# Strassen-Winograd contraction for part of the input projection of the gated-convolution chunks, with finished attention and convolution outputs staged through DRAM

A Trainium2 kernel in Tile, reviewed for correctness before it was run.

## The reference

~~~python
import jax, jax.numpy as jnp
from jax import lax
import numpy as np
D_MODEL = 4096
BATCH = 1
SEQ = 256
DEPTH = 1
MIX_WIDTH = D_MODEL
CONV_WIDTH = MIX_WIDTH // 2
ATTN_WIDTH = MIX_WIDTH - CONV_WIDTH
HEAD_DIM = 128
N_Q_HEADS = ATTN_WIDTH // HEAD_DIM
N_KV_HEADS = max(1, N_Q_HEADS // 4)
GQA_GROUP = N_Q_HEADS // N_KV_HEADS
KV_WIDTH = N_KV_HEADS * HEAD_DIM
WINDOW = 128
BLOCK = 128
DN_ALPHA = (2.0 * DEPTH) ** 0.25
DN_BETA = (8.0 * DEPTH) ** -0.25
LN_EPS = 1e-5
NEG_INF = -1e30
OFF_CB = 0
OFF_CC = OFF_CB + CONV_WIDTH
OFF_CH = OFF_CC + CONV_WIDTH
OFF_CZ = OFF_CH + CONV_WIDTH
OFF_Q = OFF_CZ + CONV_WIDTH
OFF_K = OFF_Q + ATTN_WIDTH
OFF_V = OFF_K + KV_WIDTH
OFF_AZ = OFF_V + KV_WIDTH
PROJ_WIDTH = OFF_AZ + ATTN_WIDTH
kernel_name = "hybrid_shortconv_swa_deepnorm_encoder"
def layer_norm(x, g, b):
    xf = x.astype(jnp.float32)
    mu = jnp.mean(xf, axis=-1, keepdims=True)
    var = jnp.mean(jnp.square(xf - mu), axis=-1, keepdims=True)
    y = (xf - mu) * lax.rsqrt(var + LN_EPS) * g.astype(jnp.float32) + b.astype(jnp.float32)
    return y.astype(x.dtype)
def alibi_slopes(n_heads):
    h = jnp.arange(1, n_heads + 1, dtype=jnp.float32)
    return jnp.exp2(-8.0 * h / n_heads)
def centred_short_conv(u, w):
    up = jnp.pad(u, ((0, 0), (1, 1), (0, 0)))
    return up[:, :-2] * w[0] + up[:, 1:-1] * w[1] + up[:, 2:] * w[2]
def banded_window_attention(q, k, v, sink):
    b, s, _ = q.shape
    nb = s // BLOCK
    qb = q.reshape(b, nb, BLOCK, N_KV_HEADS, GQA_GROUP, HEAD_DIM).astype(jnp.float32)
    def band(t):
        t = t.reshape(b, nb, BLOCK, N_KV_HEADS, HEAD_DIM).astype(jnp.float32)
        tp = jnp.pad(t, ((0, 0), (1, 1), (0, 0), (0, 0), (0, 0)))
        return jnp.concatenate([tp[:, :-2], tp[:, 1:-1], tp[:, 2:]], axis=2)
    kb, vb = band(k), band(v)
    scores = jnp.einsum("bnqhgd,bnkhd->bnhgqk", qb, kb) * (HEAD_DIM ** -0.5)
    blk = jnp.arange(nb, dtype=jnp.int32)[:, None]
    q_pos = blk * BLOCK + jnp.arange(BLOCK, dtype=jnp.int32)[None, :]
    k_pos = (blk - 1) * BLOCK + jnp.arange(3 * BLOCK, dtype=jnp.int32)[None, :]
    dist = jnp.abs(q_pos[:, :, None] - k_pos[:, None, :])
    valid = (dist <= WINDOW) & (k_pos[:, None, :] >= 0) & (k_pos[:, None, :] < s)
    slopes = alibi_slopes(N_Q_HEADS).reshape(N_KV_HEADS, GQA_GROUP)
    bias = -slopes[None, None, :, :, None, None] * dist[None, :, None, None].astype(jnp.float32)
    scores = jnp.where(valid[None, :, None, None], scores + bias, NEG_INF)
    sink_l = sink.astype(jnp.float32).reshape(1, 1, N_KV_HEADS, GQA_GROUP, 1, 1)
    m = jnp.maximum(jnp.max(scores, axis=-1, keepdims=True), sink_l)
    p = jnp.exp(scores - m)
    denom = jnp.sum(p, axis=-1, keepdims=True) + jnp.exp(sink_l - m)
    out = jnp.einsum("bnhgqk,bnkhd->bnqhgd", p / denom, vb)
    return out.reshape(b, s, ATTN_WIDTH).astype(q.dtype)
def hybrid_layer(x, w_in, conv_w, sink, w_out, ln_g, ln_b):
    p = x @ w_in
    c_b = p[..., OFF_CB:OFF_CC]
    c_c = p[..., OFF_CC:OFF_CH]
    c_h = p[..., OFF_CH:OFF_CZ]
    c_z = p[..., OFF_CZ:OFF_Q]
    a_q = p[..., OFF_Q:OFF_K]
    a_k = p[..., OFF_K:OFF_V]
    a_v = p[..., OFF_V:OFF_AZ]
    a_z = p[..., OFF_AZ:PROJ_WIDTH]
    y_conv = c_b * centred_short_conv(c_c * c_h, conv_w) * jax.nn.silu(c_z)
    y_attn = banded_window_attention(a_q, a_k, a_v, sink) * jax.nn.silu(a_z)
    y = jnp.concatenate([y_conv, y_attn], axis=-1) @ w_out
    return layer_norm(DN_ALPHA * x + y, ln_g, ln_b)
def setup_inputs(seed: int = 0) -> dict:
    key = jax.random.key(seed)
    ks = jax.random.split(key, 10)
    x = jax.random.normal(ks[0], (BATCH, SEQ, D_MODEL), jnp.float32)
    emb_ln_g = 1.0 + 0.02 * jax.random.normal(ks[1], (D_MODEL,), jnp.float32)
    emb_ln_b = 0.02 * jax.random.normal(ks[2], (D_MODEL,), jnp.float32)
    col_scale = (jnp.ones((PROJ_WIDTH,), jnp.float32)
                 .at[OFF_CH:OFF_CZ].set(DN_BETA)
                 .at[OFF_V:OFF_AZ].set(DN_BETA))
    w_in = (jax.random.normal(ks[3], (DEPTH, D_MODEL, PROJ_WIDTH), jnp.float32)
            * (D_MODEL ** -0.5) * col_scale)
    conv_w = jax.random.normal(ks[4], (DEPTH, 3, CONV_WIDTH), jnp.float32) * (3.0 ** -0.5)
    sink = 0.5 * jax.random.normal(ks[5], (DEPTH, N_Q_HEADS), jnp.float32)
    w_out = (jax.random.normal(ks[6], (DEPTH, MIX_WIDTH, D_MODEL), jnp.float32)
             * (MIX_WIDTH ** -0.5) * DN_BETA)
    ln_g = 1.0 + 0.02 * jax.random.normal(ks[7], (DEPTH, D_MODEL), jnp.float32)
    ln_b = 0.02 * jax.random.normal(ks[8], (DEPTH, D_MODEL), jnp.float32)
    return {"x": x, "emb_ln_g": emb_ln_g, "emb_ln_b": emb_ln_b, "w_in": w_in,
            "conv_w": conv_w, "sink": sink, "w_out": w_out, "ln_g": ln_g, "ln_b": ln_b}
def reference(x, emb_ln_g, emb_ln_b, w_in, conv_w, sink, w_out, ln_g, ln_b):
    h = layer_norm(x, emb_ln_g, emb_ln_b)
    for l in range(DEPTH):
        h = hybrid_layer(h, w_in[l], conv_w[l], sink[l], w_out[l], ln_g[l], ln_b[l])
    return h
_drawn_inputs = setup_inputs
def setup_inputs(seed=0):
    import zlib
    import numpy as np
    out = dict(_drawn_inputs(seed))
    spreads = {}
    factors = {'emb_ln_g': 2.707, 'emb_ln_b': 2.752, 'sink': 64.0, 'ln_g': 7.968, 'ln_b': 7.991}
    for name, (base, spread) in spreads.items():
        noise = np.random.default_rng([zlib.crc32(name.encode()), seed]).standard_normal(out[name].shape)
        drawn = base * np.exp(spread * noise) if base else spread * noise
        out[name] = __import__('jax').numpy.asarray(drawn.astype(out[name].dtype))
    for name, factor in factors.items():
        out[name] = (out[name] * factor).astype(out[name].dtype)
    return out
~~~

## The kernel before

This version passed the check below.

~~~python
import math
from contextlib import ExitStack
import concourse.bass as bass
import concourse.tile as tile
from concourse import mybir
from concourse._compat import with_exitstack
F32 = mybir.dt.float32
F32R = mybir.dt.float32r
AF = mybir.ActivationFunctionType
ALU = mybir.AluOpType
AX = mybir.AxisListType
P = 128
D = 4096
S = 256
KT = D // P
HEADS = 16
GROUP = 4
CONV_T = 16
WINDOW = 128
LN_EPS = 1e-5
ALPHA = 2.0 ** 0.25
NEG = -1e32
HK = KT // 2
PIECE = HK * P
CHUNKS = [512] * 7 + [256] * 2
Y_ORDER = list(range(16, 32)) + list(range(16))
C_CB, C_CC, C_CH, C_CZ, C_Q, C_K, C_V, C_AZ = 0, 4, 8, 12, 16, 20, 21, 22
NG = HEADS // GROUP
W = 512
PK = PIECE // W
NPC = KT // PK
IN_ORDER = [C_K, C_V]
for _g in range(NG):
    IN_ORDER += [C_AZ + _g, C_Q + _g]
for _c in range(NG):
    IN_ORDER += [C_CC + _c, C_CH + _c, C_CZ + _c, C_CB + _c]
N_IN = len(IN_ORDER) * NPC
@with_exitstack
def encoder_kernel(ctx: ExitStack, tc: tile.TileContext, x, emb_g, emb_b, wi, conv_w, sink, wo, ln_g, ln_b, out):
    nc = tc.nc
    PSUM = bass.MemoryType.PSUM
    const = ctx.enter_context(tc.tile_pool(name="const", bufs=1))
    wpool = ctx.enter_context(tc.tile_pool(name="wpool", bufs=3))
    small = ctx.enter_context(tc.tile_pool(name="small", bufs=4))
    ps_acc = ctx.enter_context(tc.tile_pool(name="ps_acc", bufs=4, space=PSUM))
    ps_att = ctx.enter_context(tc.tile_pool(name="ps_att", bufs=4, space=PSUM))
    ctx.enter_context(tc.manual_schedule())
    steps = [("in", ci, q) for ci in range(len(IN_ORDER)) for q in range(NPC)]
    chunks = []
    c0 = 0
    for w in CHUNKS:
        pk = PIECE // w
        chunks.append((c0, w, pk, len(steps)))
        for q in range(KT // pk):
            steps.append(("out", c0 * KT // PIECE, q))
        c0 += w
    raw, wh, wl = {}, {}, {}
    def load(j, to=None):
        if j >= len(steps):
            return
        kind, a, b = steps[j]
        if to is None:
            to = raw[j] = wpool.tile([P, PIECE], F32, name="wraw")
        nc.sync.dma_start(out=to, in_=wi[a, b] if kind == "in" else wo[a + b])
    def split_hi(j):
        over = j == len(steps) - 1
        wh[j] = wpool.tile([P, PIECE], F32R, name="whi", tag="wraw" if over else "whi")
        nc.scalar.activation(wh[j], raw[j], AF.Copy)
    def split_lo(j):
        over = j == len(steps) - 1
        wl[j] = wpool.tile([P, PIECE], F32R, name="wlo", tag="wraw" if over else "wlo")
        nc.vector.tensor_tensor(wl[j], raw.pop(j), wh[j].bitcast(F32), op=ALU.subtract)
    def split(j):
        if j < len(steps):
            split_hi(j)
            split_lo(j)
    ident = const.tile([P, P], F32, name="ident")
    nc.gpsimd.memset(ident, 1.0)
    nc.gpsimd.affine_select(ident, ident, pattern=[[1, P]], base=0, channel_multiplier=-1,
                            compare_op=ALU.is_equal, fill=0.0)
    g_c = const.tile([P, KT], F32, name="g_c")
    b_c = const.tile([P, KT], F32, name="b_c")
    cw = const.tile([P, CONV_T, 3], F32, name="cw")
    sk = const.tile([P, HEADS], F32, name="sk")
    xT = const.tile([P, KT, 2 * S], F32R, name="xT")
    musd = const.tile([P, 2, 4], F32, name="musd")
    eps_t = const.tile([P, 1], F32, name="eps_t")
    nc.vector.memset(eps_t, LN_EPS)
    acc = {}
    def mm(j):
        _, ci, q = steps[j]
        hi, lo = wh.pop(j), wl.pop(j)
        for k in range(PK):
            kt = q * PK + k
            for i in range(2):
                if kt == 0:
                    acc[ci, i] = ps_acc.tile([P, W], F32, name="acc")
                a = acc[ci, i]
                xh, xl = xT[:, kt, i * P:(i + 1) * P], xT[:, kt, S + i * P:S + (i + 1) * P]
                hk, lk = hi[:, k * W:(k + 1) * W], lo[:, k * W:(k + 1) * W]
                nc.tensor.matmul(a, xh, hk, start=(kt == 0), stop=False)
                nc.tensor.matmul(a, xh, lk, start=False, stop=False)
                nc.tensor.matmul(a, xl, hk, start=False, stop=(kt == KT - 1))
    def small_chain(dst, w):
        sd = small.tile([P, w], F32, name="sd")
        nc.scalar.activation(sd, dst[:, :, 1], AF.Sqrt, bias=eps_t)
        v = small.tile([P, w], F32, name="v")
        nc.vector.tensor_scalar(v, dst[:, :, 1], LN_EPS, -0.5, op0=ALU.add, op1=ALU.mult)
        y0 = small.tile([P, w], F32, name="y0")
        nc.vector.reciprocal(y0, sd)
        t = small.tile([P, w], F32, name="t")
        nc.vector.tensor_tensor(t, y0, y0, op=ALU.mult)
        nc.vector.tensor_tensor(t, t, v, op=ALU.mult)
        nc.vector.scalar_tensor_tensor(dst[:, :, 2], t, 1.5, y0, op0=ALU.add, op1=ALU.mult)
        nc.vector.scalar_tensor_tensor(dst[:, :, 3], dst[:, :, 0], -1.0, dst[:, :, 2], op0=ALU.mult, op1=ALU.mult)
    with tc.tile_pool(name="pro", bufs=1) as pro:
        warm = small.tile([P, 1], F32, name="sd")
        nc.scalar.activation(warm, eps_t, AF.Sqrt)
        xs = [pro.tile([P, D], F32, name=f"x{i}") for i in range(2)]
        hT = pro.tile([P, KT, S], F32, name="hT")
        def x_load(i):
            for c0, c1 in ((0, 1024), (1024, 2048), (2048, 3072), (3072, 3584), (3584, 4096)):
                nc.sync.dma_start(out=xs[i][:, c0:c1], in_=x[i * P:(i + 1) * P, c0:c1])
        first = [wpool.tile([P, PIECE], F32, name=f"first{j}", tag="whi") for j in range(2)]
        x_load(0)
        nc.sync.dma_start(out=g_c, in_=emb_g)
        nc.sync.dma_start(out=b_c, in_=emb_b)
        load(0, first[0])
        load(1, first[1])
        x_load(1)
        for j in range(2, 4):
            load(j)
        nc.sync.dma_start(out=cw, in_=conv_w)
        nc.sync.dma_start(out=sk, in_=bass.AP(tensor=sink.tensor, offset=sink.offset, ap=[[0, P], [1, HEADS]]))
        load(4)
        NQ = KT // 4
        st = [pro.tile([P, NQ, 6], F32, name=f"st{i}") for i in range(2)]
        def stats(i, c):
            nc.vector.bn_stats(st[i][:, c, :], xs[i][:, c * 512:(c + 1) * 512])
        def stats_end(i):
            nc.vector.bn_aggr(musd[:, i, 0:2], st[i])
            small_chain(musd[:, i:i + 1, :], 1)
        def norm(i, q):
            sl = slice(q * 512, (q + 1) * 512)
            nc.vector.tensor_scalar(xs[i][:, sl], xs[i][:, sl], musd[:, i, 0:1], musd[:, i, 2:3],
                                    op0=ALU.subtract, op1=ALU.mult)
        def transp(i, q, pool, name):
            pt = pool.tile([P, 4, P], F32, name=name)
            for k in range(4):
                kt = q * 4 + k
                nc.tensor.transpose(pt[:, k, :], xs[i][:, kt * P:(kt + 1) * P], ident)
            return pt
        def turned1(i, q, pt):
            for k in range(4):
                kt = q * 4 + k
                nc.scalar.activation(hT[:, kt, i * P:(i + 1) * P], pt[:, k, :], AF.Identity, scale=g_c[:, kt:kt + 1],
                                     bias=b_c[:, kt:kt + 1])
        pair = {}
        def transp2(q, tiles=(0, 1)):
            for half in range(2):
                if tiles[0] == 0:
                    pair[q, half] = ps_att.tile([P, 2, S], F32, name="att")
                for k in range(2):
                    kt = q * 4 + half * 2 + k
                    for i in tiles:
                        nc.tensor.transpose(pair[q, half][:, k, i * P:(i + 1) * P], xs[i][:, kt * P:(kt + 1) * P],
                                            ident)
        def turned2(q):
            for half in range(2):
                pt = pair.pop((q, half))
                for k in range(2):
                    kt = q * 4 + half * 2 + k
                    nc.scalar.activation(hT[:, kt, :], pt[:, k, :], AF.Identity, scale=g_c[:, kt:kt + 1],
                                         bias=b_c[:, kt:kt + 1])
        for i in range(2):
            acc[0, i] = ps_acc.tile([P, W], F32, name="acc")
        def first_mm(q, i):
            for k in range(PK):
                kt = q * PK + k
                nc.tensor.matmul(acc[0, i], hT[:, kt, i * P:(i + 1) * P], first[q][:, k * W:(k + 1) * W],
                                 start=(kt == 0), stop=False)
        def x_split(q):
            sl = slice(q * 4, q * 4 + 4)
            nc.vector.tensor_copy(xT[:, sl, 0:S], hT[:, sl, :])
            nc.vector.tensor_tensor(xT[:, sl, S:2 * S], hT[:, sl, :], xT[:, sl, 0:S].bitcast(F32), op=ALU.subtract)
        for c in range(NQ):
            stats(0, c)
        stats_end(0)
        wu = ps_att.tile([P, 512], F32, name="att")
        for _ in range(2):
            nc.tensor.matmul(wu, ident, xs[0][:, 3072:3584], start=True, stop=True)
        t0 = []
        for q in range(2):
            norm(0, q)
            t0.append(transp(0, q, ps_att, "att"))
        for q in range(2):
            turned1(0, q, t0[q])
            first_mm(q, 0)
        for q in range(2, NQ):
            norm(0, q)
        for c in range(NQ):
            stats(1, c)
        transp2(2, (0,))
        transp2(3, (0,))
        stats_end(1)
        split_hi(2)
        for q in range(NQ):
            norm(1, q)
        t1 = [transp(1, q, ps_acc, "acc") for q in range(2)]
        transp2(2, (1,))
        turned1(1, 0, t1[0])
        first_mm(0, 1)
        transp2(3, (1,))
        turned1(1, 1, t1[1])
        first_mm(1, 1)
        turned2(2)
        split_lo(2)
        load(5)
        x_split(2)
        turned2(3)
        x_split(3)
        split(3)
        load(6)
        transp2(4)
        mm(2)
        turned2(4)
        x_split(4)
        split(4)
        load(7)
        transp2(5)
        mm(3)
        turned2(5)
        x_split(5)
        split(5)
        load(8)
        transp2(6)
        mm(4)
        turned2(6)
        x_split(6)
        split(6)
        load(9)
        transp2(7)
        mm(5)
        turned2(7)
        x_split(7)
        split(7)
        load(10)
        mm(6)
        split(8)
        load(11)
        x_split(0)
        split(9)
        load(12)
        x_split(1)
    n_pro = 7
    tab = const.tile([P, 2, S], F32, name="tab")
    ya = ExitStack()
    Ya = ya.enter_context(tc.tile_pool(name="ya", bufs=1)).tile([P, HEADS, S], F32, name="Ya")
    ph = ExitStack()
    pa = ph.enter_context(tc.tile_pool(name="pa", bufs=1))
    def build_tab():
        ti = pa.tile([P, 2, S], F32, name="ti", tag="s")
        nc.gpsimd.iota(ti, pattern=[[-P, 2], [1, S]], base=0, channel_multiplier=-1,
                       allow_small_or_imprecise_dtypes=True)
        tf = pa.tile([P, 2, S], F32, name="tf", tag="p", bufs=3)
        nc.vector.tensor_scalar(tf, ti, -1.0, None, op0=ALU.mult)
        nc.vector.tensor_tensor(tf, tf, ti, op=ALU.max)
        nc.vector.tensor_scalar(ti, tf, float(WINDOW), NEG, op0=ALU.is_gt, op1=ALU.mult)
        nc.vector.tensor_tensor(tab, ti, tf, op=ALU.subtract)
    def token_tile(pool, name, ci, func, scale=1.0):
        t = pool.tile([P, 2, W], F32, name=name, tag="tm")
        for i in range(2):
            nc.scalar.activation(t[:, i, :], acc.pop((ci, i)), func, scale=scale)
        return t
    def turned(t):
        banks = []
        for b in range(2):
            ps = ps_att.tile([P, 2, S], F32, name="att")
            for c in range(2):
                for i in range(2):
                    nc.tensor.transpose(ps[:, c, i * P:(i + 1) * P], t[:, i, (2 * b + c) * P:(2 * b + c + 1) * P], ident)
            banks.append(ps)
        return banks
    def halves(hi, lo, src):
        nc.scalar.activation(hi, src, AF.Copy)
        nc.vector.tensor_tensor(lo, src, hi.bitcast(F32), op=ALU.subtract)
    st_ = {}
    kT = pa.tile([P, NG, 2, S], F32R, name="kT")
    v = pa.tile([P, 2, 2, W], F32R, name="v")
    def end_k(ci, g):
        st_["k"] = token_tile(pa, "k", ci, AF.Copy)
    def k_turn(g):
        for b, ps in enumerate(turned(st_.pop("k"))):
            halves(kT[:, 2 * b:2 * b + 2, 0, :], kT[:, 2 * b:2 * b + 2, 1, :], ps)
    def end_v(ci, g):
        for i in range(2):
            halves(v[:, i, 0, :], v[:, i, 1, :], acc.pop((ci, i)))
    def end_z(ci, g):
        st_["z"] = token_tile(pa, "z", ci, AF.Silu)
    def z_turn(g):
        zT = st_["zT"] = pa.tile([P, GROUP, S], F32, name="zT")
        for b, ps in enumerate(turned(st_.pop("z"))):
            nc.scalar.activation(zT[:, 2 * b:2 * b + 2, :], ps, AF.Copy)
    def end_q(ci, g):
        st_["q"] = token_tile(pa, "q", ci, AF.Copy, P ** -0.5)
    def q_turn(g):
        for b, ps in enumerate(turned(st_.pop("q"))):
            q = st_["q", b] = pa.tile([P, 2, 2, S], F32R, name="qhl", bufs=2)
            halves(q[:, 0, :, :], q[:, 1, :, :], ps)
    def scores(h):
        g, a = h // GROUP, h % 2
        q = st_["q", h % GROUP // 2]
        s_ps = ps_att.tile([P, 2, S], F32, name="att")
        for b in range(2):
            o = s_ps[:, b, :]
            qh, ql = q[:, 0, a, b * P:(b + 1) * P], q[:, 1, a, b * P:(b + 1) * P]
            nc.tensor.matmul(o, qh, kT[:, g, 0, :], start=True, stop=False)
            nc.tensor.matmul(o, qh, kT[:, g, 1, :], start=False, stop=False)
            nc.tensor.matmul(o, ql, kT[:, g, 0, :], start=False, stop=True)
        slope = 2.0 ** (-8.0 * (h + 1) / HEADS)
        s = pa.tile([P, 2, S], F32, name="s")
        nc.vector.scalar_tensor_tensor(s, tab, slope, s_ps, op0=ALU.mult, op1=ALU.add)
        m = small.tile([P, 2], F32, name="m")
        nc.vector.tensor_reduce(m, s, axis=AX.X, op=ALU.max)
        nm = small.tile([P, 2], F32, name="nm")
        nc.vector.tensor_scalar(nm, m, sk[:, h:h + 1], -1.0, op0=ALU.max, op1=ALU.mult)
        p = pa.tile([P, 2, S], F32, name="p", bufs=3)
        den = small.tile([P, 2], F32, name="den")
        es = small.tile([P, 2], F32, name="es")
        for b in range(2):
            nc.scalar.activation(p[:, b, :], s[:, b, :], AF.Exp, bias=nm[:, b:b + 1], accum_out=den[:, b:b + 1])
        nc.scalar.activation(es, nm, AF.Exp, bias=sk[:, h:h + 1])
        nc.vector.tensor_tensor(den, den, es, op=ALU.add)
        rd = small.tile([P, 2], F32, name="rd")
        nc.vector.reciprocal(rd, den)
        for b in range(2):
            nc.vector.tensor_scalar(p[:, b, :], p[:, b, :], rd[:, b:b + 1], None, op0=ALU.mult)
        st_["p", h] = p
    def p_tr(h):
        p = st_.pop(("p", h))
        t_ps = ps_att.tile([P, 2, S], F32, name="att")
        for kb in range(2):
            for b in range(2):
                nc.tensor.transpose(t_ps[:, kb, b * P:(b + 1) * P], p[:, b, kb * P:(kb + 1) * P], ident)
        t = st_["pT", h] = pa.tile([P, 2, 2, S], F32R, name="pT", bufs=2)
        halves(t[:, 0, :, :], t[:, 1, :, :], t_ps)
    def pv(h):
        t, g = st_.pop(("pT", h)), h // GROUP
        o_ps = ps_att.tile([P, S], F32, name="att")
        for kb in range(2):
            vh, vl = v[:, kb, 0, g * P:(g + 1) * P], v[:, kb, 1, g * P:(g + 1) * P]
            nc.tensor.matmul(o_ps, vh, t[:, 0, kb, :], start=(kb == 0), stop=False)
            nc.tensor.matmul(o_ps, vh, t[:, 1, kb, :], start=False, stop=False)
            nc.tensor.matmul(o_ps, vl, t[:, 0, kb, :], start=False, stop=(kb == 1))
        nc.vector.tensor_tensor(Ya[:, h, :], o_ps, st_["zT"][:, h % GROUP, :], op=ALU.mult)
    pc = Yc = None
    def end_cc(ci, c):
        nonlocal pc, Yc
        if c == 0:
            ph.close()
            pc = ph.enter_context(tc.tile_pool(name="pc", bufs=1))
            Yc = pc.tile([P, CONV_T, S], F32, name="Yc")
        st_["c"] = token_tile(pc, "cc", ci, AF.Copy)
    def end_ch(ci, c):
        u = st_["u"] = pc.tile([P, 2, W], F32, name="u", tag="ug")
        for i in range(2):
            nc.vector.tensor_tensor(u[:, i, :], acc.pop((ci, i)), st_["c"][:, i, :], op=ALU.mult)
    def conv(c):
        t = st_["t"] = pc.tile([P, 4, S], F32, name="t")
        for b, ps in enumerate(turned(st_.pop("u"))):
            for a in range(2):
                k, d, u = 4 * c + 2 * b + a, t[:, 2 * b + a, :], ps[:, a, :]
                nc.scalar.activation(d, u, AF.Identity, scale=cw[:, k, 1:2])
                nc.vector.scalar_tensor_tensor(d[:, 1:S], u[:, 0:S - 1], cw[:, k, 0:1], d[:, 1:S],
                                               op0=ALU.mult, op1=ALU.add)
                nc.vector.scalar_tensor_tensor(d[:, 0:S - 1], u[:, 1:S], cw[:, k, 2:3], d[:, 0:S - 1],
                                               op0=ALU.mult, op1=ALU.add)
    def end_cz(ci, c):
        st_["s"] = token_tile(pc, "sz", ci, AF.Silu)
    def end_cb(ci, c):
        g = st_["g"] = pc.tile([P, 2, W], F32, name="g", tag="ug")
        for i in range(2):
            nc.vector.tensor_tensor(g[:, i, :], acc.pop((ci, i)), st_["s"][:, i, :], op=ALU.mult)
    def gate(c):
        for b, ps in enumerate(turned(st_.pop("g"))):
            nc.vector.tensor_tensor(Yc[:, 4 * c + 2 * b:4 * c + 2 * b + 2, :], ps, st_["t"][:, 2 * b:2 * b + 2, :],
                                    op=ALU.mult)
    def y_split(q):
        y = Ya[:, 4 * q:4 * q + 4, :] if q < 4 else Yc[:, 4 * q - 16:4 * q - 12, :]
        d = xT[:, 4 * q:4 * q + 4, :]
        halves(d[:, :, 0:S], d[:, :, S:2 * S], y)
    build_tab()
    later = {}
    def at(j, fn, *a):
        later.setdefault(j, []).append((fn, a))
    ENDS = [(C_AZ, end_z), (C_V, end_v), (C_K, end_k), (C_Q, end_q), (C_CZ, end_cz), (C_CH, end_ch), (C_CC, end_cc),
            (C_CB, end_cb)]
    def chunk_end(j, ci):
        c0, fn = next((c, f) for c, f in ENDS if IN_ORDER[ci] >= c)
        g = IN_ORDER[ci] - c0
        fn(ci, g)
        turn = {end_z: z_turn, end_k: k_turn, end_q: q_turn, end_ch: conv, end_cb: gate}.get(fn)
        if turn:
            at(j + 1, turn, g)
        if fn is end_q:
            h = g * GROUP
            for t, f, a in ((2, scores, 0), (2, scores, 1), (3, scores, 2), (4, p_tr, 0), (4, p_tr, 1), (4, scores, 3),
                            (5, pv, 0), (5, p_tr, 2), (6, pv, 1), (6, p_tr, 3), (7, pv, 2), (8, pv, 3)):
                at(j + t, f, h + a)
    for j in range(n_pro, N_IN):
        _, ci, q = steps[j]
        mm(j)
        for fn, a in later.pop(j, []):
            fn(*a)
        if ci == len(IN_ORDER) - 1 and q < NPC - 1:
            y_split(q)
        if q == NPC - 1:
            chunk_end(j, ci)
        load(j + 6)
        split(j + 3)
    ncs = len(chunks)
    res = {}
    p2 = R = st2 = ms2 = rows = t5 = lhs5 = None
    def bcast(src, a, n):
        return bass.AP(tensor=src.tensor, offset=src.offset + a, ap=[[0, P], [1, n]])
    emb_gr, emb_br = ctx_rows["g"], ctx_rows["b"]
    def open_p2():
        nonlocal p2, R, st2, ms2, rows, t5, lhs5
        ph.close()
        ya.close()
        p2 = ctx.enter_context(tc.tile_pool(name="p2", bufs=1))
        R = p2.tile([P, 2, D], F32, name="R")
        st2 = [p2.tile([P, ncs, 6], F32, name=f"s2{i}") for i in range(2)]
        ms2 = p2.tile([P, 2, 4], F32, name="ms2")
        rows = p2.tile([P, D], F32R, name="rows")
        t5 = p2.tile([P, 2, P], F32, name="t5")
        nc.vector.memset(t5, 0.0)
        nc.vector.memset(t5[:, :, 3:5], 1.0)
        lhs5 = p2.tile([P, 2, P], F32R, name="lhs5")
    def build_rows():
        for src, slots_h, slot_l in ((ln_g, (0, 1), 2), (ln_b, (3,), 4)):
            w = p2.tile([KT, P], F32, name="lnw")
            nc.sync.dma_start(out=w, in_=src.rearrange("(a b) -> a b", b=P))
            hl = p2.tile([KT, 2, P], F32R, name="lnhl")
            nc.vector.tensor_copy(hl[:, 0, :], w)
            nc.vector.tensor_tensor(hl[:, 1, :], w, hl[:, 0, :].bitcast(F32), op=ALU.subtract)
            for r in slots_h:
                nc.sync.dma_start(out=rows[r:r + 1, :].bitcast(F32), in_=hl[:, 0, :].bitcast(F32))
            nc.sync.dma_start(out=rows[slot_l:slot_l + 1, :].bitcast(F32), in_=hl[:, 1, :].bitcast(F32))
    def res_load(n):
        if n >= ncs:
            return
        c0, w, _, _ = chunks[n]
        t = "z" if n == ncs - 1 else ""
        gb = p2.tile([P, 3, w], F32, name="gb" + t)
        xc = p2.tile([P, 2, w], F32, name="xc" + t)
        nc.sync.dma_start(out=gb[:, 0, :], in_=bcast(emb_gr, c0, w))
        nc.sync.dma_start(out=gb[:, 1, :], in_=bcast(emb_br, c0, w))
        nc.sync.dma_start(out=gb[:, 2, :], in_=bcast(ln_g, c0, w))
        for i in range(2):
            nc.sync.dma_start(out=xc[:, i, :], in_=x[i * P:(i + 1) * P, c0:c0 + w])
        res[n] = gb, xc
    def residual(n):
        gb, xc = res[n]
        for i in range(2):
            nc.vector.tensor_scalar(xc[:, i, :], xc[:, i, :], musd[:, i, 0:1], musd[:, i, 2:3],
                                    op0=ALU.subtract, op1=ALU.mult)
            nc.vector.tensor_tensor(xc[:, i, :], xc[:, i, :], gb[:, 0, :], op=ALU.mult)
            nc.vector.tensor_tensor(xc[:, i, :], xc[:, i, :], gb[:, 1, :], op=ALU.add)
    oacc = {}
    def mm_out(j, n, halves, k0=0, k1=None):
        c0, w, pk, j0 = chunks[n]
        hi, lo = wh[j], wl[j]
        for k in range(k0, k1 or pk):
            s = (j - j0) * pk + k
            for i in halves:
                if s == 0:
                    oacc[n, i] = ps_acc.tile([P, 512], F32, name="acc")[:, 0:w]
                o = oacc[n, i]
                yh, yl = xT[:, s, i * P:(i + 1) * P], xT[:, s, S + i * P:S + (i + 1) * P]
                hk, lk = hi[:, k * w:(k + 1) * w], lo[:, k * w:(k + 1) * w]
                nc.tensor.matmul(o, yh, hk, start=(s == 0), stop=False)
                nc.tensor.matmul(o, yh, lk, start=False, stop=False)
                nc.tensor.matmul(o, yl, hk, start=False, stop=(s == KT - 1))
    def end_out(n, i):
        c0, w, _, _ = chunks[n]
        r = R[:, i, c0:c0 + w]
        nc.vector.scalar_tensor_tensor(r, res[n][1][:, i, :], ALPHA, oacc.pop((n, i)), op0=ALU.mult, op1=ALU.add)
        nc.vector.bn_stats(st2[i][:, n, :], r)
        return r
    def end_out2(n, i, r):
        nc.vector.tensor_tensor(r, r, res[n][0][:, 2, :], op=ALU.mult)
    def finish_lhs(n, i):
        r = end_out(n, i)
        nc.vector.bn_aggr(ms2[:, i, 0:2], st2[i])
        small_chain(ms2[:, i:i + 1, :], 1)
        ch = small.tile([P, 1], F32R, name="ch")
        c = ms2[:, i, 3:4]
        nc.vector.tensor_copy(ch, c)
        nc.vector.tensor_tensor(t5[:, i, 1:2], c, ch.bitcast(F32), op=ALU.subtract)
        nc.vector.tensor_copy(t5[:, i, 0:3:2], ch.bitcast(F32).to_broadcast([P, 2]))
        end_out2(n, i, r)
    def finish_tr(i):
        tp = ps_att.tile([P, P], F32, name="att")
        nc.tensor.transpose(tp, t5[:, i, :], ident)
        nc.scalar.activation(lhs5[0:5, i, :], tp[0:5, :], AF.Copy)
    def finish_out(i, cs):
        for c in cs:
            sl = slice(c * 512, (c + 1) * 512)
            sh = ps_att.tile([P, 512], F32, name="att")
            nc.tensor.matmul(sh, lhs5[0:5, i, :], rows[0:5, sl], start=True, stop=True)
            nc.vector.scalar_tensor_tensor(R[:, i, sl], R[:, i, sl], ms2[:, i, 2:3], sh, op0=ALU.mult, op1=ALU.add)
            if c % 2 == 1 and c < 7 or c >= 6:
                s0 = c if c >= 6 else c - 1
                sl = slice(s0 * 512, (c + 1) * 512)
                (nc.sync if c % 4 == 1 or c == 6 else nc.scalar).dma_start(out=out[i * P:(i + 1) * P, sl], in_=R[:, i, sl])
    for n, (c0, w, pk, j0) in enumerate(chunks):
        npc = KT // pk
        for q in range(npc):
            j = j0 + q
            mm_out(j, n, (0,) if n == ncs - 1 else (0, 1))
            for fn, a in later.pop(j, []):
                fn(*a)
            if j == N_IN:
                y_split(NPC - 1)
            if j == N_IN + 1:
                open_p2()
                res_load(0)
            load(j + 6)
            if j + 3 < len(steps) - 1:
                split(j + 3)
            if j + 4 == len(steps) - 1:
                split(j + 4)
            if q == (0 if n == ncs - 1 else 5 if n == 0 else min(2, npc - 1)):
                residual(n)
            if n == 1 and q == 4:
                build_rows()
                nc.scalar.activation(small.tile([P, 1], F32, name="sd"), eps_t, AF.Sqrt)
            if n == ncs - 3 and q == 4:
                res_load(ncs - 1)
        if n < ncs - 1:
            for i in range(2):
                end_out2(n, i, end_out(n, i))
            if n + 1 < ncs - 1:
                res_load(n + 1)
    last_mm = chunks[-1][3]
    n = ncs - 1
    finish_lhs(n, 0)
    mm_out(last_mm, n, (1,))
    mm_out(last_mm + 1, n, (1,))
    finish_tr(0)
    mm_out(last_mm + 2, n, (1,), 0, 2)
    finish_out(0, range(0, 4))
    mm_out(last_mm + 2, n, (1,), 2, 8)
    mm_out(last_mm + 3, n, (1,), 0, 1)
    finish_out(0, range(4, 8))
    mm_out(last_mm + 3, n, (1,), 1, 8)
    finish_lhs(n, 1)
    finish_tr(1)
    finish_out(1, range(8))
ctx_rows = {}
_OUTS = [((S, D), 'float32')]
def kernel(**inputs):
    import numpy as _np
    import concourse.bacc as _bacc
    import concourse.tile as _tile
    from concourse import mybir as _mybir
    from concourse.bass_utils import run_bass_kernel_spmd as _run
    a = {k: _np.asarray(v) for k, v in inputs.items()}
    col = lambda v: _np.ascontiguousarray(v.reshape(KT, P).T)
    wi = a["w_in"].reshape(NPC, PK, P, len(IN_ORDER), W)[:, :, :, IN_ORDER].transpose(3, 0, 2, 1, 4)
    wi = _np.ascontiguousarray(wi.reshape(len(IN_ORDER), NPC, P, PIECE))
    wo4 = a["w_out"].reshape(KT, P, D)[Y_ORDER].transpose(1, 0, 2)
    cuts = _np.cumsum([0] + CHUNKS)
    wo = _np.concatenate([wo4[:, :, c0:c1].reshape(P, -1) for c0, c1 in zip(cuts[:-1], cuts[1:])], axis=1)
    wo = _np.ascontiguousarray(wo.reshape(P, -1, PIECE).transpose(1, 0, 2))
    arrays = {
        "x": _np.ascontiguousarray(a["x"].reshape(S, D)),
        "emb_g": col(a["emb_ln_g"]),
        "emb_b": col(a["emb_ln_b"]),
        "wi": wi,
        "conv_w": _np.ascontiguousarray(a["conv_w"].reshape(3, CONV_T, P).transpose(2, 1, 0)),
        "sink": _np.ascontiguousarray(a["sink"].reshape(HEADS)),
        "wo": wo,
        "ln_g": _np.ascontiguousarray(a["ln_g"].reshape(D)),
        "ln_b": _np.ascontiguousarray(a["ln_b"].reshape(D)),
        "emb_g_row": _np.ascontiguousarray(a["emb_ln_g"].reshape(D)),
        "emb_b_row": _np.ascontiguousarray(a["emb_ln_b"].reshape(D)),
    }
    nc = _bacc.Bacc("TRN2", target_bir_lowering=False, num_devices=1)
    ap = {}
    for k, v in arrays.items():
        ap[k] = nc.dram_tensor(f"in_{k}", v.shape, _mybir.dt.from_np(v.dtype), kind="ExternalInput").ap()
    o = nc.dram_tensor("out_0", (S, D), _mybir.dt.float32, kind="ExternalOutput").ap()
    ctx_rows["g"], ctx_rows["b"] = ap["emb_g_row"], ap["emb_b_row"]
    with _tile.TileContext(nc) as tc:
        encoder_kernel(tc, ap["x"], ap["emb_g"], ap["emb_b"], ap["wi"], ap["conv_w"], ap["sink"], ap["wo"],
                       ap["ln_g"], ap["ln_b"], o)
    r = _run(nc, [{f"in_{k}": v for k, v in arrays.items()}], core_ids=[0])
    return r.results[0]["out_0"].reshape(1, S, D)
~~~

## The change

For the 13 projection chunks from the first `C_CZ` to the second-to-last, the first 12 of 32 contraction tiles are taken two at a time as 2×2 block products. These use seven multiplications instead of eight, which saves tensor-engine time. Weight sums are built on chip by `sums`, activation sums once by `x_sums`, and shared products gather in two extra PSUM banks that `pair_sums` and `whole` fold into the ordinary accumulators. SBUF space for the activation sums comes from parking finished attention and convolution outputs in DRAM tiles and reloading them before the output projection.

~~~diff
--- before.py
+++ after.py
@@ -33,20 +33,46 @@
 for _g in range(NG):
     IN_ORDER += [C_AZ + _g, C_Q + _g]
 for _c in range(NG):
     IN_ORDER += [C_CC + _c, C_CH + _c, C_CZ + _c, C_CB + _c]
-N_IN = len(IN_ORDER) * NPC
+NS = 6
+HW = W // 2
+HT = S // 2
+S_FIRST = IN_ORDER.index(C_CZ)
+S_LAST = len(IN_ORDER) - 2
+S_UNITS = "s S s S S s S s S S s".split()
+def units(ci):
+    if not S_FIRST <= ci <= S_LAST:
+        return [("in", ci, q) for q in range(NPC)]
+    q, p, us = 2 * NS // PK, 0, []
+    for u in S_UNITS:
+        if u == "s":
+            us.append(("in", ci, q))
+            q += 1
+        else:
+            us.append(("pair", ci, p))
+            p += 1
+    assert q == NPC and p == NS
+    return us
+IN_STEPS = [u for ci in range(len(IN_ORDER)) for u in units(ci)]
+IN_PIECES = [u[1:] for u in IN_STEPS if u[0] == "in"]
+IN_PAIRS = [u[1:] for u in IN_STEPS if u[0] == "pair"]
+N_IN = len(IN_STEPS)
 @with_exitstack
-def encoder_kernel(ctx: ExitStack, tc: tile.TileContext, x, emb_g, emb_b, wi, conv_w, sink, wo, ln_g, ln_b, out):
+def encoder_kernel(ctx: ExitStack, tc: tile.TileContext, x, emb_g, emb_b, wi, ws, conv_w, sink, wo, ln_g, ln_b, out):
     nc = tc.nc
     PSUM = bass.MemoryType.PSUM
     const = ctx.enter_context(tc.tile_pool(name="const", bufs=1))
     wpool = ctx.enter_context(tc.tile_pool(name="wpool", bufs=3))
     small = ctx.enter_context(tc.tile_pool(name="small", bufs=4))
     ps_acc = ctx.enter_context(tc.tile_pool(name="ps_acc", bufs=4, space=PSUM))
-    ps_att = ctx.enter_context(tc.tile_pool(name="ps_att", bufs=4, space=PSUM))
+    pps = ExitStack()
+    ps_att = pps.enter_context(tc.tile_pool(name="ps_att", bufs=4, space=PSUM))
+    ps_p = None
+    dram = ctx.enter_context(tc.tile_pool(name="dram", bufs=1, space=bass.MemoryType.DRAM))
+    yd = [dram.tile([P, GROUP, S], F32, name=f"yd{q}") for q in range(NPC - 1)]
     ctx.enter_context(tc.manual_schedule())
-    steps = [("in", ci, q) for ci in range(len(IN_ORDER)) for q in range(NPC)]
+    steps = list(IN_STEPS)
     chunks = []
     c0 = 0
     for w in CHUNKS:
         pk = PIECE // w
@@ -60,17 +86,29 @@
             return
         kind, a, b = steps[j]
         if to is None:
             to = raw[j] = wpool.tile([P, PIECE], F32, name="wraw")
-        nc.sync.dma_start(out=to, in_=wi[a, b] if kind == "in" else wo[a + b])
+        if kind == "pair":
+            nc.sync.dma_start(out=to[:, 0:4 * HW], in_=ws[IN_PAIRS.index((a, b))])
+        else:
+            nc.sync.dma_start(out=to, in_=wi[IN_PIECES.index((a, b))] if kind == "in" else wo[a + b])
+    def sums(j):
+        if j >= len(steps) or steps[j][0] != "pair":
+            return
+        r = raw[j].rearrange("p (b w) -> p b w", w=HW)
+        nc.vector.tensor_tensor(r[:, 4:6, :], r[:, 1:3, :], r[:, 0:1, :].to_broadcast([P, 2, HW]), op=ALU.add)
+        nc.vector.tensor_tensor(r[:, 6, :], r[:, 5, :], r[:, 1, :], op=ALU.add)
+        nc.vector.tensor_tensor(r[:, 7, :], r[:, 6, :], r[:, 3, :], op=ALU.add)
+    def part(j, t):
+        return t[:, HW:] if steps[j][0] == "pair" else t
     def split_hi(j):
         over = j == len(steps) - 1
         wh[j] = wpool.tile([P, PIECE], F32R, name="whi", tag="wraw" if over else "whi")
-        nc.scalar.activation(wh[j], raw[j], AF.Copy)
+        nc.scalar.activation(part(j, wh[j]), part(j, raw[j]), AF.Copy)
     def split_lo(j):
         over = j == len(steps) - 1
         wl[j] = wpool.tile([P, PIECE], F32R, name="wlo", tag="wraw" if over else "wlo")
-        nc.vector.tensor_tensor(wl[j], raw.pop(j), wh[j].bitcast(F32), op=ALU.subtract)
+        nc.vector.tensor_tensor(part(j, wl[j]), part(j, raw.pop(j)), part(j, wh[j]).bitcast(F32), op=ALU.subtract)
     def split(j):
         if j < len(steps):
             split_hi(j)
             split_lo(j)
@@ -89,19 +127,39 @@
     acc = {}
     def mm(j):
         _, ci, q = steps[j]
         hi, lo = wh.pop(j), wl.pop(j)
+        first = j == 0 or steps[j - 1][1] != ci
+        last = j == N_IN - 1 or steps[j + 1][1] != ci
         for k in range(PK):
             kt = q * PK + k
             for i in range(2):
-                if kt == 0:
+                if first and k == 0:
                     acc[ci, i] = ps_acc.tile([P, W], F32, name="acc")
                 a = acc[ci, i]
                 xh, xl = xT[:, kt, i * P:(i + 1) * P], xT[:, kt, S + i * P:S + (i + 1) * P]
                 hk, lk = hi[:, k * W:(k + 1) * W], lo[:, k * W:(k + 1) * W]
-                nc.tensor.matmul(a, xh, hk, start=(kt == 0), stop=False)
+                nc.tensor.matmul(a, xh, hk, start=(first and k == 0), stop=False)
                 nc.tensor.matmul(a, xh, lk, start=False, stop=False)
-                nc.tensor.matmul(a, xl, hk, start=False, stop=(kt == KT - 1))
+                nc.tensor.matmul(a, xl, hk, start=False, stop=(last and k == PK - 1))
+    pacc, SC = {}, None
+    def mm_pair(j):
+        _, ci, p = steps[j]
+        hi, lo = (t.pop(j).rearrange("p (b w) -> p b w", w=HW) for t in (wh, wl))
+        if p == 0:
+            for k in range(2):
+                pacc[ci, k] = ps_p.tile([P, 2, HW], F32, name="pacc")
+        a, b = 2 * p, 2 * p + 1
+        x = lambda kt, i: (xT[:, kt, i * HT:(i + 1) * HT], xT[:, kt, S + i * HT:S + (i + 1) * HT])
+        sc = lambda k: (SC[:, p, 0, k, :], SC[:, p, 1, k, :])
+        p0, p1, c0, c1 = pacc[ci, 0], pacc[ci, 1], acc[ci, 0], acc[ci, 1]
+        for (ah, al), w, o, own in ((x(a, 0), 2, p0[:, 0, :], True), (x(b, 0), 3, c0[:, 0:HW], False),
+                                    (sc(3), 1, c0[:, HW:W], False), (x(b, 1), 7, c1[:, 0:HW], False),
+                                    (sc(0), 5, p1[:, 1, :], True), (sc(1), 6, p0[:, 1, :], True),
+                                    (sc(2), 4, p1[:, 0, :], True)):
+            nc.tensor.matmul(o, ah, hi[:, w, :], start=(own and p == 0), stop=False)
+            nc.tensor.matmul(o, ah, lo[:, w, :], start=False, stop=False)
+            nc.tensor.matmul(o, al, hi[:, w, :], start=False, stop=(own and p == NS - 1))
     def small_chain(dst, w):
         sd = small.tile([P, w], F32, name="sd")
         nc.scalar.activation(sd, dst[:, :, 1], AF.Sqrt, bias=eps_t)
         v = small.tile([P, w], F32, name="v")
@@ -253,10 +311,8 @@
         load(12)
         x_split(1)
     n_pro = 7
     tab = const.tile([P, 2, S], F32, name="tab")
-    ya = ExitStack()
-    Ya = ya.enter_context(tc.tile_pool(name="ya", bufs=1)).tile([P, HEADS, S], F32, name="Ya")
     ph = ExitStack()
     pa = ph.enter_context(tc.tile_pool(name="pa", bufs=1))
     def build_tab():
         ti = pa.tile([P, 2, S], F32, name="ti", tag="s")
@@ -351,21 +407,69 @@
             vh, vl = v[:, kb, 0, g * P:(g + 1) * P], v[:, kb, 1, g * P:(g + 1) * P]
             nc.tensor.matmul(o_ps, vh, t[:, 0, kb, :], start=(kb == 0), stop=False)
             nc.tensor.matmul(o_ps, vh, t[:, 1, kb, :], start=False, stop=False)
             nc.tensor.matmul(o_ps, vl, t[:, 0, kb, :], start=False, stop=(kb == 1))
-        nc.vector.tensor_tensor(Ya[:, h, :], o_ps, st_["zT"][:, h % GROUP, :], op=ALU.mult)
-    pc = Yc = None
+        if h % GROUP == 0:
+            st_["ya"] = pa.tile([P, GROUP, S], F32, name="ya")
+        nc.vector.tensor_tensor(st_["ya"][:, h % GROUP, :], o_ps, st_["zT"][:, h % GROUP, :], op=ALU.mult)
+        if h % GROUP == GROUP - 1:
+            nc.sync.dma_start(out=yd[g], in_=st_["ya"])
+    pc = None
+    def open_pc():
+        nonlocal pc, SC, ps_att, ps_p
+        ph.close()
+        pc = ph.enter_context(tc.tile_pool(name="pc", bufs=1))
+        SC = pc.tile([P, NS, 2, 4, HT], F32R, name="SC")
+        pps.close()
+        ps_att = pps.enter_context(tc.tile_pool(name="ps_att2", bufs=2, space=PSUM))
+        ps_p = pps.enter_context(tc.tile_pool(name="ps_p", bufs=2, space=PSUM))
+    def x_sums(q):
+        sl = slice(4 * q, 4 * q + 4)
+        xf = pc.tile([P, 2, 2, S], F32, name="xf", tag="ug")
+        nc.vector.tensor_tensor(xf.rearrange("p r k t -> p (r k) t"), xT[:, sl, 0:S].bitcast(F32),
+                                xT[:, sl, S:2 * S].bitcast(F32), op=ALU.add)
+        a11, a12, a21, a22 = (xf[:, :, k, i * HT:(i + 1) * HT] for i in range(2) for k in range(2))
+        s = pc.tile([P, 2, 4, HT], F32, name="s", tag="t")
+        for k, o0, o1, op in ((0, a21, a22, ALU.subtract), (1, s[:, :, 0, :], a11, ALU.subtract),
+                              (2, a11, a21, ALU.subtract), (3, a12, s[:, :, 1, :], ALU.add)):
+            nc.vector.tensor_tensor(s[:, :, k, :], o0, o1, op=op)
+        for r in range(2):
+            halves(SC[:, 2 * q + r, 0, :, :], SC[:, 2 * q + r, 1, :, :], s[:, r, :, :])
+    def pair_sums(ci):
+        e = st_["e", ci] = pc.tile([P, 2, 2, HW], F32, name="e")
+        u2 = pc.tile([P, HW], F32, name="u2")
+        p0, p1 = (pacc.pop((ci, k)) for k in range(2))
+        nc.scalar.activation(e[:, 0, 0, :], p0[:, 0, :], AF.Copy)
+        nc.vector.tensor_tensor(u2, p0[:, 0, :], p0[:, 1, :], op=ALU.add)
+        nc.vector.tensor_tensor(e[:, 1, 0, :], u2, p1[:, 0, :], op=ALU.add)
+        nc.vector.tensor_tensor(e[:, 0, 1, :], p1[:, 1, :], u2, op=ALU.subtract)
+        nc.vector.tensor_tensor(e[:, 1, 1, :], p1[:, 1, :], e[:, 1, 0, :], op=ALU.subtract)
+    def whole(t, ci):
+        e = st_.pop(("e", ci))
+        for i in range(2):
+            nc.vector.tensor_tensor(t[:, i, :], acc.pop((ci, i)), e[:, i, :, :].rearrange("p b w -> p (b w)"),
+                                    op=ALU.add)
+    def conv_tile(name, ci, func):
+        if ("e", ci) not in st_:
+            return token_tile(pc, name, ci, func)
+        t = pc.tile([P, 2, W], F32, name=name, tag="tm")
+        whole(t, ci)
+        if func is not AF.Copy:
+            nc.scalar.activation(t, t, func)
+        return t
+    def product(name, ci, t):
+        u = pc.tile([P, 2, W], F32, name=name, tag="ug")
+        if ("e", ci) in st_:
+            whole(u, ci)
+            nc.vector.tensor_tensor(u, u, t, op=ALU.mult)
+        else:
+            for i in range(2):
+                nc.vector.tensor_tensor(u[:, i, :], acc.pop((ci, i)), t[:, i, :], op=ALU.mult)
+        return u
     def end_cc(ci, c):
-        nonlocal pc, Yc
-        if c == 0:
-            ph.close()
-            pc = ph.enter_context(tc.tile_pool(name="pc", bufs=1))
-            Yc = pc.tile([P, CONV_T, S], F32, name="Yc")
-        st_["c"] = token_tile(pc, "cc", ci, AF.Copy)
+        st_["c"] = conv_tile("cc", ci, AF.Copy)
     def end_ch(ci, c):
-        u = st_["u"] = pc.tile([P, 2, W], F32, name="u", tag="ug")
-        for i in range(2):
-            nc.vector.tensor_tensor(u[:, i, :], acc.pop((ci, i)), st_["c"][:, i, :], op=ALU.mult)
+        st_["u"] = product("u", ci, st_["c"])
     def conv(c):
         t = st_["t"] = pc.tile([P, 4, S], F32, name="t")
         for b, ps in enumerate(turned(st_.pop("u"))):
             for a in range(2):
@@ -375,19 +479,22 @@
                                                op0=ALU.mult, op1=ALU.add)
                 nc.vector.scalar_tensor_tensor(d[:, 0:S - 1], u[:, 1:S], cw[:, k, 2:3], d[:, 0:S - 1],
                                                op0=ALU.mult, op1=ALU.add)
     def end_cz(ci, c):
-        st_["s"] = token_tile(pc, "sz", ci, AF.Silu)
+        st_["s"] = conv_tile("sz", ci, AF.Silu)
     def end_cb(ci, c):
-        g = st_["g"] = pc.tile([P, 2, W], F32, name="g", tag="ug")
-        for i in range(2):
-            nc.vector.tensor_tensor(g[:, i, :], acc.pop((ci, i)), st_["s"][:, i, :], op=ALU.mult)
+        st_["g"] = product("g", ci, st_["s"])
     def gate(c):
+        y = st_["yc"] = pc.tile([P, 4, S], F32, name="yc")
         for b, ps in enumerate(turned(st_.pop("g"))):
-            nc.vector.tensor_tensor(Yc[:, 4 * c + 2 * b:4 * c + 2 * b + 2, :], ps, st_["t"][:, 2 * b:2 * b + 2, :],
-                                    op=ALU.mult)
+            nc.vector.tensor_tensor(y[:, 2 * b:2 * b + 2, :], ps, st_["t"][:, 2 * b:2 * b + 2, :], op=ALU.mult)
+        if c < NG - 1:
+            nc.sync.dma_start(out=yd[NG + c], in_=y)
+    def y_load(q):
+        t = st_["y", q] = pc.tile([P, GROUP, S], F32, name="yl", bufs=2)
+        nc.sync.dma_start(out=t, in_=yd[q])
     def y_split(q):
-        y = Ya[:, 4 * q:4 * q + 4, :] if q < 4 else Yc[:, 4 * q - 16:4 * q - 12, :]
+        y = st_.pop(("y", q)) if q < NPC - 1 else st_.pop("yc")
         d = xT[:, 4 * q:4 * q + 4, :]
         halves(d[:, :, 0:S], d[:, :, S:2 * S], y)
     build_tab()
     later = {}
@@ -406,29 +513,44 @@
             h = g * GROUP
             for t, f, a in ((2, scores, 0), (2, scores, 1), (3, scores, 2), (4, p_tr, 0), (4, p_tr, 1), (4, scores, 3),
                             (5, pv, 0), (5, p_tr, 2), (6, pv, 1), (6, p_tr, 3), (7, pv, 2), (8, pv, 3)):
                 at(j + t, f, h + a)
+    c_ch0 = IN_ORDER.index(C_CH)
     for j in range(n_pro, N_IN):
-        _, ci, q = steps[j]
-        mm(j)
+        kind, ci, q = steps[j]
+        mm_pair(j) if kind == "pair" else mm(j)
         for fn, a in later.pop(j, []):
             fn(*a)
-        if ci == len(IN_ORDER) - 1 and q < NPC - 1:
-            y_split(q)
-        if q == NPC - 1:
-            chunk_end(j, ci)
+        if ci == len(IN_ORDER) - 1:
+            if q < NPC - 1:
+                y_load(q)
+            if q:
+                y_split(q - 1)
+        if kind == "pair" and q == NS - 1:
+            at(j + 1, pair_sums, ci)
+        if ci == c_ch0 and q in (1, 3, 5):
+            x_sums(q // 2)
+        if steps[j + 1][1] != ci or j == N_IN - 1:
+            if ci == c_ch0 - 1:
+                open_pc()
+            if S_FIRST <= ci <= S_LAST:
+                at(j + 1, chunk_end, j + 1, ci)
+            else:
+                chunk_end(j, ci)
         load(j + 6)
+        sums(j + 4)
         split(j + 3)
     ncs = len(chunks)
     res = {}
     p2 = R = st2 = ms2 = rows = t5 = lhs5 = None
     def bcast(src, a, n):
         return bass.AP(tensor=src.tensor, offset=src.offset + a, ap=[[0, P], [1, n]])
     emb_gr, emb_br = ctx_rows["g"], ctx_rows["b"]
     def open_p2():
-        nonlocal p2, R, st2, ms2, rows, t5, lhs5
+        nonlocal p2, R, st2, ms2, rows, t5, lhs5, ps_att
         ph.close()
-        ya.close()
+        pps.close()
+        ps_att = ctx.enter_context(tc.tile_pool(name="ps_att3", bufs=4, space=PSUM))
         p2 = ctx.enter_context(tc.tile_pool(name="p2", bufs=1))
         R = p2.tile([P, 2, D], F32, name="R")
         st2 = [p2.tile([P, ncs, 6], F32, name=f"s2{i}") for i in range(2)]
         ms2 = p2.tile([P, 2, 4], F32, name="ms2")
@@ -567,10 +689,12 @@
     from concourse import mybir as _mybir
     from concourse.bass_utils import run_bass_kernel_spmd as _run
     a = {k: _np.asarray(v) for k, v in inputs.items()}
     col = lambda v: _np.ascontiguousarray(v.reshape(KT, P).T)
-    wi = a["w_in"].reshape(NPC, PK, P, len(IN_ORDER), W)[:, :, :, IN_ORDER].transpose(3, 0, 2, 1, 4)
-    wi = _np.ascontiguousarray(wi.reshape(len(IN_ORDER), NPC, P, PIECE))
+    w_in = a["w_in"].reshape(KT, P, len(IN_ORDER), W)[:, :, IN_ORDER]
+    wi = _np.stack([w_in[q * PK:(q + 1) * PK, :, ci].transpose(1, 0, 2).reshape(P, PIECE) for ci, q in IN_PIECES])
+    ws = _np.stack([_np.stack([w_in[2 * p + k, :, ci, h * HW:(h + 1) * HW] for k, h in ((0, 1), (1, 1), (0, 0), (1, 0))],
+                              axis=1).reshape(P, 4 * HW) for ci, p in IN_PAIRS])
     wo4 = a["w_out"].reshape(KT, P, D)[Y_ORDER].transpose(1, 0, 2)
     cuts = _np.cumsum([0] + CHUNKS)
     wo = _np.concatenate([wo4[:, :, c0:c1].reshape(P, -1) for c0, c1 in zip(cuts[:-1], cuts[1:])], axis=1)
     wo = _np.ascontiguousarray(wo.reshape(P, -1, PIECE).transpose(1, 0, 2))
@@ -578,8 +702,9 @@
         "x": _np.ascontiguousarray(a["x"].reshape(S, D)),
         "emb_g": col(a["emb_ln_g"]),
         "emb_b": col(a["emb_ln_b"]),
         "wi": wi,
+        "ws": ws,
         "conv_w": _np.ascontiguousarray(a["conv_w"].reshape(3, CONV_T, P).transpose(2, 1, 0)),
         "sink": _np.ascontiguousarray(a["sink"].reshape(HEADS)),
         "wo": wo,
         "ln_g": _np.ascontiguousarray(a["ln_g"].reshape(D)),
@@ -593,8 +718,8 @@
         ap[k] = nc.dram_tensor(f"in_{k}", v.shape, _mybir.dt.from_np(v.dtype), kind="ExternalInput").ap()
     o = nc.dram_tensor("out_0", (S, D), _mybir.dt.float32, kind="ExternalOutput").ap()
     ctx_rows["g"], ctx_rows["b"] = ap["emb_g_row"], ap["emb_b_row"]
     with _tile.TileContext(nc) as tc:
-        encoder_kernel(tc, ap["x"], ap["emb_g"], ap["emb_b"], ap["wi"], ap["conv_w"], ap["sink"], ap["wo"],
+        encoder_kernel(tc, ap["x"], ap["emb_g"], ap["emb_b"], ap["wi"], ap["ws"], ap["conv_w"], ap["sink"], ap["wo"],
                        ap["ln_g"], ap["ln_b"], o)
     r = _run(nc, [{f"in_{k}": v for k, v in arrays.items()}], core_ids=[0])
     return r.results[0]["out_0"].reshape(1, S, D)
~~~

## The check

The check is the build for the chip, then a run in the instruction-level simulator with its race detector on. The run must end, and the outputs must be finite and agree with the reference within bounds. The ways it can end:

A. it passes
B. a data race: two accesses to the same memory (SBUF, PSUM or DRAM) that nothing orders, a PSUM bank conflict among them
C. a semaphore race: a wait that different increments can meet, or an increment or clear that is not ordered with a wait and can change what the wait sees
D. deadlock or hang: instructions wait on each other for ever, whether the build finds the cycle, the simulator stops, or the run times out
E. NaN or inf turns up in an output or on the way
F. wrong values: finite, but they differ from the reference by more than the check allows
G. a read of memory that was never written or still holds another tile's data, or an access out of bounds
H. the build refuses the kernel: no space, an operand or instruction that the hardware rules do not allow, or a check of the builder such as low-precision accumulation
I. the chip stops the program with an error

## The review, before the run

**Algebra.** Weight blocks arrive as B12, B22, B11, B21. `sums` makes r4=B22+B12, r5=B11+B12, r6=r5+B22, r7=r6+B21. `x_sums` makes s0=A21−A22, s1=s0−A11, s2=A11−A21, s3=A12+s1. This is Winograd's form with signs flipped:
- C11 = M1 + A12·B21
- C12 = s0·r5 + s3·B22 − (M1+M6)
- C21 = M1+M6+M7 + A22·r7
- C22 = s0·r5 − (M1+M6+M7)

`mm_pair`, `pair_sums` and `whole` match these term by term. Host packing of `ws` and `wi` agrees with the loads.

**PSUM accumulation in `pacc`: least trust.** Each tile is `[P, 2, HW]`, which is 2·256·4 = 2 KiB, exactly one bank. It holds two accumulation groups that stay open over six pairs. Every own product uses `start=(own and p == 0)`, so each bank gets two starts.

The Trainium skill's PSUM page says a starting matmul clears the written-bits of the whole bank over the quadrants it writes. A later non-starting matmul overwrites wherever the bit is clear. At p=0 the order is:
1. `p0[:, 0, :]` starts and collects M1.
2. `p1[:, 1, :]` starts and collects M5.
3. `p0[:, 1, :]` starts, clearing the bits under M1.
4. `p1[:, 0, :]` starts, clearing the bits under M5.

At p=1 the first `hi` matmul into `p0[:, 0, :]` has start=False and finds clear bits, so it overwrites. M1 and M5 lose their p=0 terms. M6 and M7 started last in their banks and keep theirs.

M1 enters all four output blocks and M5 enters two, in all 13 chunks. A lost product is one contraction tile of 32, in operands mixed on the assumption that the terms cancel. By the page's account, the result on the chip is a finite error of tens of percent, far above rounding. The old kernel never had this pattern: `scores` puts two groups in one bank but finishes the first before starting the second.

**Two PSUM operands.** `nc.vector.tensor_tensor(u2, p0[:, 0, :], p0[:, 1, :], op=ALU.add)` reads both inputs from PSUM. The same skill page allows one; the second reads as zeros with no error, which would drop M6. A builder check might refuse it instead. `e[:, 0, 0, :]` already holds M1 in SBUF and could have been the first operand.

**`acc` banks: safe.** Each Strassen chunk opens with an ordinary step that starts the whole 512-column bank once. The pair products for `c0` and `c1` use start=False. The last unit is ordinary and carries the stop. Four slots cover the deferred `chunk_end`.

**Counts: safe.** `S_UNITS` has five `s` (q=3..7) and six `S` (p=0..5), so N_IN = 13·8 + 13·11 = 247. `x_sums(0..2)` fills `SC` for p=0..5 during chunk 11, before chunk 12 reads it.

**Uninitialised reads: none found.** Pair splits write from column `HW` on, and `mm_pair` reads blocks 1..7 only. `sums(j + 4)` runs one iteration before the `split` of that step.

**Slots and order: safe.** `pair_sums` runs in the chunk's last step, before the next chunk's first pair needs the two `ps_p` slots. `turned` needs two `ps_att2` banks and has two. The last `pv` runs at j=87, before `open_pc` closes `pa`. `conv` and `gate` do not overlap on tag `t`.

**DRAM staging: safe.** `yd[0..6]` are written long before chunk 25 loads them, and Tile tracks the tiles. `y_split(q - 1)` follows the last `mm` reading those rows of `xT`. `gate(3)` runs at step 247 before `y_split(7)`.

**Space: safe.** PSUM totals 4+2+2 banks, then 4+4. Pool `pc` is about 53 KiB on roughly 141 KiB. Closing `ps_att` while the later `dram` and `pc` pools stay open is a small build risk.

**Sync queue: no cycle.** The slot of each weight load waits on an earlier step's split, as before; the `yd` stores and `y_load` are now in the same queue, and a load written behind them also waits for them to issue.

Chances: A 8%, B 2%, C 1%, D 3%, E 2%, F 67%, G 2%, H 13%, I 2%.

Forecast: F

## The result

The version was refused by the build.

~~~text
AssertionError: tensor_tensor: in0 and in1 cannot both be in PSUM; an instruction reads at most one non-scalar input from PSUM (copy one to SBUF first)
  line 722, in kernel: encoder_kernel(tc, ap["x"], ap["emb_g"], ap["emb_b"], ap["wi"], ap["ws"], ap["conv_w"], ap["sink"], ap["wo"],
  line 522, in encoder_kernel: fn(*a)
  line 442, in pair_sums: nc.vector.tensor_tensor(u2, p0[:, 0, :], p0[:, 1, :], op=ALU.add)
~~~

## The repair

A later version passed the same check. Against the failing version:

~~~diff
--- before.py
+++ after.py
@@ -152,13 +152,14 @@
         x = lambda kt, i: (xT[:, kt, i * HT:(i + 1) * HT], xT[:, kt, S + i * HT:S + (i + 1) * HT])
         sc = lambda k: (SC[:, p, 0, k, :], SC[:, p, 1, k, :])
         p0, p1, c0, c1 = pacc[ci, 0], pacc[ci, 1], acc[ci, 0], acc[ci, 1]
-        for (ah, al), w, o, own in ((x(a, 0), 2, p0[:, 0, :], True), (x(b, 0), 3, c0[:, 0:HW], False),
-                                    (sc(3), 1, c0[:, HW:W], False), (x(b, 1), 7, c1[:, 0:HW], False),
-                                    (sc(0), 5, p1[:, 1, :], True), (sc(1), 6, p0[:, 1, :], True),
-                                    (sc(2), 4, p1[:, 0, :], True)):
-            nc.tensor.matmul(o, ah, hi[:, w, :], start=(own and p == 0), stop=False)
+        for (ah, al), w, o, opens, closes in (
+                (x(a, 0), 2, p0[:, 0, :], True, False), (x(b, 0), 3, c0[:, 0:HW], False, False),
+                (sc(3), 1, c0[:, HW:W], False, False), (x(b, 1), 7, c1[:, 0:HW], False, False),
+                (sc(0), 5, p1[:, 1, :], True, False), (sc(1), 6, p0[:, 1, :], False, True),
+                (sc(2), 4, p1[:, 0, :], False, True)):
+            nc.tensor.matmul(o, ah, hi[:, w, :], start=(opens and p == 0), stop=False)
             nc.tensor.matmul(o, ah, lo[:, w, :], start=False, stop=False)
-            nc.tensor.matmul(o, al, hi[:, w, :], start=False, stop=(own and p == NS - 1))
+            nc.tensor.matmul(o, al, hi[:, w, :], start=False, stop=(closes and p == NS - 1))
     def small_chain(dst, w):
         sd = small.tile([P, w], F32, name="sd")
         nc.scalar.activation(sd, dst[:, :, 1], AF.Sqrt, bias=eps_t)
@@ -439,7 +440,7 @@
         u2 = pc.tile([P, HW], F32, name="u2")
         p0, p1 = (pacc.pop((ci, k)) for k in range(2))
         nc.scalar.activation(e[:, 0, 0, :], p0[:, 0, :], AF.Copy)
-        nc.vector.tensor_tensor(u2, p0[:, 0, :], p0[:, 1, :], op=ALU.add)
+        nc.vector.tensor_tensor(u2, e[:, 0, 0, :], p0[:, 1, :], op=ALU.add)
         nc.vector.tensor_tensor(e[:, 1, 0, :], u2, p1[:, 0, :], op=ALU.add)
         nc.vector.tensor_tensor(e[:, 0, 1, :], p1[:, 1, :], u2, op=ALU.subtract)
         nc.vector.tensor_tensor(e[:, 1, 1, :], p1[:, 1, :], e[:, 1, 0, :], op=ALU.subtract)
~~~

## Which parts matter

Each of these was run through the same check:

- only the part of the repair at lines 155 to 161 (from `for (ah, al), w, o, own in ((x(a, 0), 2, p0[:, 0, :], True), (x(b, 0),`) of the failing version: was refused by the build, as before

## Why

**The fault.** One line of `pair_sums` breaks an operand rule:

`nc.vector.tensor_tensor(u2, p0[:, 0, :], p0[:, 1, :], op=ALU.add)`

Both inputs are views of `p0`. That tile is `pacc[ci, 0]`, allocated in `mm_pair` by `ps_p.tile([P, 2, HW], F32, name="pacc")`, and `ps_p` is opened in `open_pc` with `space=PSUM`. So in0 and in1 both lie in PSUM, and the message says an instruction reads at most one non-scalar input from there.

**How the message comes about.** The operands' memory spaces are known when the instruction is created, so no data and no scheduling are involved.
- `IN_ORDER` has 2 + 8 entries before the convolution chunks, so `S_FIRST` is 12.
- Chunks 0 to 11 have 8 steps each, which puts chunk 12 at steps 96 to 106.
- The last `S` in `S_UNITS` is index 9, so pair p=5 is step 105, and `at(j + 1, pair_sums, ci)` queues the call for step 106.
- At step 106 the loop reaches `fn(*a)` (line 522), which calls `pair_sums`, and line 442 raises the assertion.

This is the first call of `pair_sums`, so the build stops there and nothing is simulated.

**What the repair does.** The operative line is

`nc.vector.tensor_tensor(u2, e[:, 0, 0, :], p0[:, 1, :], op=ALU.add)`

The preceding `nc.scalar.activation(e[:, 0, 0, :], p0[:, 0, :], AF.Copy)` has already put the first product into the F32 SBUF tile `e`. The sum is therefore the same and only one input remains in PSUM. This cures the fault and does not merely silence the check: the instruction now obeys the operand rule and still computes M1 + M6. The three vector operations after it, on `u2`, `p1` and `e`, each already had one PSUM input.

**The other part.** The change in `mm_pair` from `own` to `opens` and `closes` has nothing to do with this message. Applied alone, it was refused by the build as before.

By the skill's account of PSUM it is still a real repair, of a second fault behind the first. In the failing version each of the two banks gets two starting matmuls at p=0: `p0[:, 0, :]` then `p0[:, 1, :]`, and `p1[:, 1, :]` then `p1[:, 0, :]`. A start clears the written-bits of the whole bank in the quadrants it writes. The first product in each bank would then be overwritten at p=1 and lose its p=0 term. With `opens`, only the first product issued in each bank starts. The second uses disjoint columns, finds its bits clear, and overwrites on its first matmul.

**What is not settled.** The line 442 change without the `mm_pair` change was not run. The runs therefore do not show whether that version builds, or whether it then fails on values. Nor do they show whether moving the stop flag with `closes` matters to the check; the skill page says `last_mm` has no observable effect on hardware. The full repair passed the check, so nothing else in the failing version needed changing for it to pass.

## On a chip

Yes, it would do harm if it got past the builder. The Trainium skill's page "PSUM — Partial Sum Buffer" says a VectorE instruction given two PSUM tensor inputs reads the second as zeros and reports no error. By the code, `u2` would then lack `p0[:, 1, :]`, and three of the four blocks of `e` would be silently wrong in all 13 paired chunks; this was not run.

## The review in hindsight

The review named the cause but chose another letter. It quoted line 442, cited the one-PSUM-input rule, and suggested the operand the repair uses: "`e[:, 0, 0, :]` already holds M1 in SBUF and could have been the first operand."

What went wrong is the weight given to "A builder check might refuse it instead." The sentence was right, but the review treated a refusal as a side possibility, with 13% for every kind of build refusal, and put 67% on values.

The code shows that both operands' spaces are fixed when the instruction is created: both come from `ps_p`, opened with `space=PSUM`. A breach of a static operand rule should be weighed first as a build refusal, because the build comes before any numeric comparison. The kernel's other two-input vector operations keep at most one input in PSUM, for example `acc.pop((ci, i))` against an SBUF tile in `whole`, so this line stood out.

The argument about two starts per bank agrees with the skill page and with the `mm_pair` part of the repair. Its effect on this version could not be seen, because the build stopped earlier.

## What to carry to other kernels

When results are combined straight out of accumulators, write down the memory space of each tensor input of every vector instruction; at most one may be PSUM, and the build refuses a `tensor_tensor` with two. If one value has already been copied to SBUF at full precision, read the copy. When two faults are found, ask which one an earlier stage can see: an operand rule can stop the build before wrong values are ever computed. Where two accumulation groups stay open in one bank over the same 32-partition quadrants, let only the first matmul issued there start and, as the repair does, only the last one stop, check that the first writes all of those quadrants, and keep the groups on disjoint columns.
